# A change to a kernel

A Trainium2 kernel in Tile. Each change is traced through the code before it is run; then its result is given, and at the end why.

## The inputs

From the reference program:

~~~python
D_MODEL = 1024
BATCH = 1
SEQ = 512
DEPTH = 2
N_A_LAYERS = DEPTH // 2
N_B_LAYERS = DEPTH - N_A_LAYERS
HEAD_DIM = 64
MIX_WIDTH = D_MODEL
MEM_HEADS = 4
MEM_WIDTH = MEM_HEADS * HEAD_DIM
MAIN_WIDTH = MIX_WIDTH - MEM_WIDTH
CHUNK = 128
A_GROUPS = 6
A_GROUP_DIM = MAIN_WIDTH // A_GROUPS
FOX_HEADS = MAIN_WIDTH // HEAD_DIM
Q_BLOCK = 128
N_MEM = 256
D_FF = -(-8 * D_MODEL // (3 * 256)) * 256
RMS_EPS = 1e-6
LN_EPS = 1e-5
FORGET_BIAS = 4.0
kernel_name = "yoco_gmlp_fox_memory_hybrid"
_drawn_inputs = setup_inputs
def setup_inputs(seed: int = 0) -> dict:
    key = jax.random.key(seed)
    ks = jax.random.split(key, 24)
    f32 = jnp.float32
    def dense(k, shape, fan_in):
        return jax.random.normal(k, shape, f32) * (fan_in ** -0.5)
    def gain(k, shape):
        return 1.0 + 0.05 * jax.random.normal(k, shape, f32)
    x = jax.random.normal(ks[0], (BATCH, SEQ, D_MODEL), f32)
    mem = jax.random.normal(ks[1], (BATCH, N_MEM, D_MODEL), f32)
    w_shared_kv = jnp.concatenate([
        dense(ks[19], (D_MODEL, 2 * MAIN_WIDTH), D_MODEL),
        0.1 * dense(ks[20], (D_MODEL, FOX_HEADS), D_MODEL)], axis=-1)
    return {
        'x': x,
        'mem': mem,
        'ln_mix_pre': gain(ks[2], (DEPTH, D_MODEL)),
        'ln_mix_post': gain(ks[3], (DEPTH, D_MODEL)),
        'ln_ffn_pre': gain(ks[4], (DEPTH, D_MODEL)),
        'ln_ffn_post': gain(ks[5], (DEPTH, D_MODEL)),
        'ln_mem': gain(ks[6], (DEPTH, D_MODEL)),
        'w_mem_kv': dense(ks[7], (DEPTH, D_MODEL, 2 * MEM_WIDTH), D_MODEL),
        'w_out': dense(ks[8], (DEPTH, MIX_WIDTH, D_MODEL), MIX_WIDTH),
        'w_ffn_gate': dense(ks[9], (DEPTH, D_MODEL, D_FF), D_MODEL),
        'w_ffn_up': dense(ks[10], (DEPTH, D_MODEL, D_FF), D_MODEL),
        'w_ffn_down': dense(ks[11], (DEPTH, D_FF, D_MODEL), D_FF),
        'w_in_a': dense(ks[12], (N_A_LAYERS, D_MODEL, 2 * MAIN_WIDTH + MEM_WIDTH), D_MODEL),
        'w_spatial': dense(ks[13], (N_A_LAYERS, A_GROUPS, CHUNK, CHUNK), CHUNK),
        'b_spatial': 1.0 + 0.05 * jax.random.normal(ks[14], (N_A_LAYERS, A_GROUPS, CHUNK), f32),
        'ln_v_g': gain(ks[15], (N_A_LAYERS, MAIN_WIDTH)),
        'ln_v_b': 0.02 * jax.random.normal(ks[16], (N_A_LAYERS, MAIN_WIDTH), f32),
        'ln_shared': gain(ks[17], (D_MODEL,)),
        'w_shared_kv': w_shared_kv,
        'b_forget': FORGET_BIAS + 0.1 * jax.random.normal(ks[18], (FOX_HEADS,), f32),
        'w_in_b': dense(ks[21], (N_B_LAYERS, D_MODEL, MAIN_WIDTH + MEM_WIDTH), D_MODEL),
    }
def setup_inputs(seed=0):
    import zlib
    import numpy as np
    out = dict(_drawn_inputs(seed))
    spreads = {}
    factors = {'ln_mem': 5.18,
     'ln_v_b': 5.969,
     'b_forget': 28.472,
     'b_spatial': 2.788,
     'ln_v_g': 4.021,
     'ln_shared': 8.0}
    for name, (base, spread) in spreads.items():
        noise = np.random.default_rng([zlib.crc32(name.encode()), seed]).standard_normal(out[name].shape)
        drawn = base * np.exp(spread * noise) if base else spread * noise
        out[name] = jnp.asarray(drawn.astype(out[name].dtype))
    for name, factor in factors.items():
        out[name] = (out[name] * factor).astype(out[name].dtype)
    return out
~~~

## The kernel

This version passes the check below. Parts that the changes do not touch are left out, as marked.

~~~python
from contextlib import ExitStack
import concourse.bass as bass
import concourse.tile as tile
from concourse import mybir
from concourse._compat import with_exitstack
F32 = mybir.dt.float32
F32R = mybir.dt.float32r
BF16 = mybir.dt.bfloat16
AF = mybir.ActivationFunctionType
ALU = mybir.AluOpType
AX = mybir.AxisListType
PSUM = bass.MemoryType.PSUM
P = 128
T = 512
D = 1024
KT = 8
TB = T // P
NMEM = 256
MAIN = 768
NG = 6
HID = 22
HEADS = 12
MH = 4
RMS_EPS = 1e-6
LN_EPS = 1e-5
NEG = -1.0e30
G_MIX_PRE, G_MIX_POST, G_FFN_PRE, G_FFN_POST, G_MEM, G_SHARED = 0, 2, 4, 6, 8, 10
HALVES = ((0, 256), (256, 512))
FULL = (0, 512)
ORDER = (6, 7, 0, 1, 2, 3, 4, 5)
@with_exitstack
def hybrid(ctx: ExitStack, tc: tile.TileContext, i: dict, out: bass.AP):
    nc = tc.nc
    cp = ctx.enter_context(tc.tile_pool(name="const", bufs=1))
    ap = ctx.enter_context(tc.tile_pool(name="acts", bufs=36))
    yp = ctx.enter_context(tc.tile_pool(name="plain", bufs=12))
    tp = ctx.enter_context(tc.tile_pool(name="temps", bufs=4))
    wp = ctx.enter_context(tc.tile_pool(name="weights", bufs=4))
    sp = ctx.enter_context(tc.tile_pool(name="small", bufs=8))
    pp = ctx.enter_context(tc.tile_pool(name="psum", bufs=3, space=PSUM))
    n_of = {}
    last_load, last_exp = [None], [None]
    def name(s):
        n_of[s] = n_of.get(s, 0) + 1
        return f"{s}_{n_of[s]}"
    def act(s, dt=F32R, shape=(P, T)):
        return ap.tile(list(shape), dt, tag="a", name=name(s))
    def plain(s, shape=(P, T), dt=F32):
        return yp.tile(list(shape), dt, tag="y", name=name(s))
    def prob(s, shape=(P, T)):
        return tp.tile(list(shape), F32, tag="p", name=name(s), bufs=6)
    def temp(s, shape=(P, T), tag="t", bufs=4, dt=F32):
        return tp.tile(list(shape), dt, tag=tag, name=name(s), bufs=bufs)
    def small(s, n=4, dt=F32):
        return sp.tile([P, n], dt, tag=f"s{n}", name=name(s))
    def ps(tag, shape=(P, T), s="ps"):
        return pp.tile(list(shape), F32, tag=tag, name=name(s), bufs=2 if tag == "tr" else 3)
    V, A, PE, G = nc.vector, nc.scalar, nc.tensor, nc.gpsimd
    def zeros():
        t = plain("zeros", dt=BF16)
        V.memset(t, 0.0)
        return t
    def idle(n, t, behind=None):
        def run():
            o = ps("tr", s="idle")
            for _ in range(n):
                PE.matmul(o, t[:, :P], t, start=True, stop=True)
        if behind is None:
            return run()
        with tc.issue_after(behind.ins):
            run()
    zero = zeros()
    idle(10, zero)
    gains = cp.tile([P, 11 * 8 + 8], F32, name="gains")
    nc.scalar.dma_start(gains, i["gains"])
    def gain(block, k):
        c = block * KT + k
        return gains[:, c : c + 1]
    ident = cp.tile([P, P], F32, name="ident")
# ... lines 80 to 83 left out
    tri = cp.tile([P, T], F32R, name="tri")
    G.affine_select(out=tri, in_=tmp, pattern=[[1, T]], compare_op=ALU.is_ge,
                    fill=0.0, base=0, channel_multiplier=-1)
    ident_b = cp.tile([P, P], BF16, name="ident_b")
# ... lines 88 to 92 left out
    neg = cp.tile([P, P], BF16, name="neg")
    V.tensor_copy(neg, neg_f[:, :P])
    avg = cp.tile([P, 1], F32, name="avg")
    V.memset(avg, 1.0 / D)
    mhalf = cp.tile([P, 4], F32, name="mhalf")
    V.memset(mhalf, -0.5)
    rms_eps = cp.tile([P, 1], F32, name="rms_eps")
    V.memset(rms_eps, RMS_EPS)
    early = cp.tile([P, 1], F32, name="early")
    A.activation(early, avg, AF.Copy, scale=2.0)
    def pair_of_parts(n=512, aside=False):
        if aside:
            return act("whi"), act("wlo")
        return (wp.tile([P, 512], F32R, tag="hi", name=name("whi"), bufs=8)[:, :n],
                wp.tile([P, 512], F32R, tag="lo", name=name("wlo"), bufs=8)[:, :n])
    def cut(pair, w):
        return [(pair[0][:, d : d + w], pair[1][:, d : d + w]) for d in range(0, pair[0].shape[1], w)]
    def loaded(src):
        raw = wp.tile([P, 1024], F32, tag="raw", name=name("raw"), bufs=4)
        last_load[0] = nc.sync.dma_start(raw, src)
        return raw
    def prepared(src, shape, eng=None):
        raw = wp.tile([P, 1024], F32, tag="raw", name=name("raw"), bufs=4)
        n = shape[0] * shape[1]
        dst = raw[:, :n].rearrange("p (a b) -> p a b", a=src.shape[1]) if len(src.shape) == 3 else raw[:, :n]
        last_load[0] = nc.sync.dma_start(dst, src)
        return weight_parts(raw, shape, eng)
    def weight_parts(raw, shape, eng=None):
        n = shape[0] * shape[1]
        parts = []
        for d in range(0, n, 512):
            pair = pair_of_parts(min(512, n - d))
            split(raw[:, d : min(d + 512, n)], *pair, eng)
            parts += cut(pair, shape[1])
        return parts
    def moving_pair(src, aside=False):
        raw = wp.tile([P, 1024], F32, tag="raw", name=name("raw"), bufs=4)
        last_load[0] = nc.sync.dma_start(raw.rearrange("p (m c) -> p m c", m=4), src)
        four = raw.rearrange("p (m k c) -> p m k c", m=4, k=2)
        parts = []
        for x in range(2):
            hi, lo = (t.rearrange("p (m c) -> p m c", m=4) for t in pair_of_parts(aside=aside))
            split(four[:, :, x, :], hi, lo)
            parts.append((hi, lo))
        return parts
    def out_weights(layer, kp, dh, aside=False):
        return moving_pair(i["w_out"][layer, 4 * dh : 4 * dh + 4, :, 256 * kp : 256 * kp + 256]
                           .rearrange("m p c -> p m c"), aside)
    def down_weights(layer, k, dh, aside=False):
        return moving_pair(i["w_down"][layer, 4 * dh : 4 * dh + 4, :, k : k + 2, :]
                           .rearrange("m p k c -> p m (k c)"), aside)
    def token_products(o, x, w, tb, start, stop):
        c = slice(tb * P, (tb + 1) * P)
        return mm3(o.rearrange("p (m c) -> p m c", c=P), (x[0][:, c], x[1][:, c]), w, start, stop)
    def mm3(o, w, x, start, stop, more=False):
        PE.matmul(o, w[0], x[0], start=start, stop=False, skip_group_check=more)
        PE.matmul(o, w[0], x[1], start=False, stop=False, skip_group_check=more)
        return PE.matmul(o, w[1], x[0], start=False, stop=stop, skip_group_check=more)
    def group(ws, xs, cols, tags, nk=KT, what="ps", after={}, lag=0):
        c0, c1 = cols
        outs = [ps(t, (P, c1 - c0), s=what) for t in tags]
        def step(b, k):
            mm3(outs[b], ws[b][k], (xs[k][0][:, c0:c1], xs[k][1][:, c0:c1]), k == 0, k == nk - 1)
        last = len(ws) - 1
        for k in range(nk):
            for b in range(last):
                step(b, k)
            for x in range(0 if k == lag else k, k + 1) if k >= lag else ():
                step(last, x)
            if k in after:
                after[k]()
        return outs
    def queue(blocks):
        fs, loads = [], {}
        for load, some in blocks:
            loads.setdefault(max(len(fs) - 3, 0), []).append(load)
            fs += some
        def run(n):
            for f in (*loads.get(n, ()), fs[n]):
                f()
        return [lambda n=n: run(n) for n in range(len(fs))]
    def take(pieces, n):
        some = pieces[:n]
        del pieces[:n]
        return some
    def later(src_dst):
        with tc.issue_after(last_load[0].ins):
            for dst, src in src_dst:
                nc.sync.dma_start(dst, src)
    def split(src, hi, lo, eng=None):
        A.copy(hi, src)
        (eng or V).tensor_sub(lo, src, hi)
    def scaled_parts(src, g, hi, lo):
        A.activation(hi, src, AF.Copy, scale=g)
        V.scalar_tensor_tensor(out=lo, in0=src, scalar=g, in1=hi, op0=ALU.mult, op1=ALU.subtract)
    def broadcast(r4, tbs, o, c0):
        for tb in tbs:
            PE.matmul(o[:, tb * P - c0 : (tb + 1) * P - c0], r4[:, tb : tb + 1].to_broadcast([P, P]),
                      ident, start=True, stop=True)
    def rsqrt(dst, src, n):
        G.tensor_tensor(out=dst, in0=src, in1=mhalf[:, :n], op=ALU.pow)
    class Norm:
        def __init__(self, width=T):
            self.r4 = small("r4")
            self.acc, self.width = None, width
        def add(self, src):
            if self.acc is None:
                self.acc = temp("acc", tag="acc", bufs=2)
                A.activation(self.acc, src, AF.Square)
            else:
                sq = temp("sq")
                A.activation(sq, src, AF.Square)
                V.tensor_add(self.acc, self.acc, sq)
        def finish(self, cols):
            c0, c1 = cols
            tbs = range(c0 // P, c1 // P)
            t0, t1 = c0 // P, c1 // P
            st = ps("tr", (P, 4), s="st")
            for tb in tbs:
                some = self.sums(tb, cols)
                for n, sq in enumerate(some):
                    PE.matmul(st[:, tb : tb + 1], sq, avg, start=n == 0, stop=n == len(some) - 1)
            v = small("var")
            V.tensor_scalar_add(v[:, t0:t1], st[:, t0:t1], RMS_EPS)
            rsqrt(self.r4[:, t0:t1], v[:, t0:t1], t1 - t0)
        def sums(self, tb, cols):
            return [self.acc[:, c + tb * P : c + (tb + 1) * P] for c in range(0, T, self.width)]
        def spread(self, cols, dst=None):
            c0, c1 = cols
            rb = ps("tr", (P, c1 - c0), s="rb")
            broadcast(self.r4, range(c0 // P, c1 // P), rb, c0)
            if dst is None:
                return rb
            V.tensor_copy(dst[:, c0:c1], rb)
    class PairNorm(Norm):
        def __init__(self):
            self.r4 = small("r4")
            self.sq = {}
        def pair(self, j, cols):
            c0, c1 = cols
            self.sq[j, cols] = prob("sq", (P, 2, 256))
            A.activation(self.sq[j, cols], h[:, 2 * j : 2 * j + 2, c0:c1], AF.Square)
            if j:
                V.tensor_add(self.sq[0, cols], self.sq[0, cols], self.sq[j, cols])
        def sums(self, tb, cols):
            c = slice(tb * P - cols[0], (tb + 1) * P - cols[0])
            return [self.sq[0, cols][:, x, c] for x in range(2)]
    h = cp.tile([P, KT, T], F32, name="h")
    rbc = cp.tile([P, T], F32, name="rbc")
    def normed_parts(block, k, cols, hi, lo):
        c0, c1 = cols
        scaled_parts(h[:, k, c0:c1], gain(block, k), hi[:, c0:c1], lo[:, c0:c1])
    def parts(s):
        return [(act(f"{s}hi"), act(f"{s}lo")) for _ in range(KT)]
    mem_kv = []
    rmem = cp.tile([P, NMEM], F32, name="rmem")
    r4m = cp.tile([P, 2], F32, name="r4m")
    def load_mem():
        tiles = [plain("mem", (P, 2, NMEM)) for _ in range(KT // 2)]
        for k2, t in enumerate(tiles):
            nc.sync.dma_start(t, i["mem"][:, 2 * k2 : 2 * k2 + 2, :])
        return tiles
    def mem_sums(memt):
        norm = Norm(NMEM)
        for t in memt:
            norm.add(t.rearrange("p a b -> p (a b)"))
        return norm
    def rows(j):
        return slice(64 * j, 64 * j + 64), slice(64 - 64 * j, 128 - 64 * j)
    def stacked(f, cols, q, eng=None):
        c0, c1 = cols
        for j in range(2):
            own, other = rows(j)
            A.copy(q[j][own, c0:c1], f[own, c0:c1])
            (eng or V).tensor_sub(q[j][other, c0:c1], f[own, c0:c1], q[j][own, c0:c1])
    def mem_key_weights(layer):
        return [prepared(i["w_mem_k"][layer, m], (KT, P)) for m in range(2)]
    def mem_inputs(layer, memt):
        xs = []
        for k in range(KT):
            t = act("mparts", shape=(P, 2, NMEM))
            scaled_parts(memt[k // 2][:, k % 2, :], gain(G_MEM + layer, k), t[:, 0, :], t[:, 1, :])
            xs.append((t[:, 0, :], t[:, 1, :]))
        return xs
# ... lines 277 to 296 left out
            o = ps("mm", (P, 256), s="memv")
# ... lines 298 to 306 left out
    def store(src, mixed, m):
        mixed[m] = act("mixedhi"), act("mixedlo")
        split(src, *mixed[m])
    joined = {}
    def join(o, mixed, m, j):
        own, _ = rows(j)
        if j == 0:
            mixed[m] = act("mixedhi"), act("mixedlo")
            f = joined[m] = temp("f", tag="acc", bufs=2)
        else:
            f = temp("f")
        A.copy(f[:64, :], o[64:, :])
        V.tensor_add(joined[m][own, :], o[:64, :], f[:64, :])
        if j:
            return lambda: split(joined[m], *mixed[m])
    class Softmax:
        def __init__(self):
            self.nmx, self.sm = small("nmx"), small("sm")
            self.p, self.tr = {}, {}
        def weigh(self, tb, lg, p):
            c = slice(tb, tb + 1)
            V.reduce_max(out=self.nmx[:, c], in_=lg, axis=AX.X, negate=True)
            last_exp[0] = A.activation(p, lg, AF.Exp, bias=self.nmx[:, c], accum_out=self.sm[:, c])
            self.p[tb] = p
        def norm(self, tb):
            if tb % 2:
                return
            V.reciprocal(self.sm[:, tb : tb + 2], self.sm[:, tb : tb + 2])
            for x in (tb + 1, tb):
                V.tensor_scalar_mul(self.p[x], self.p[x], self.sm[:, x : x + 1])
        def turn(self, n, pieces):
            tr = ps("tr", s="tr")
            hi, lo = temp("pT", dt=F32R), temp("pT", dt=F32R)
            for at, src in enumerate(pieces):
                PE.transpose(tr[:, at * P : (at + 1) * P], src, ident)
            w = len(pieces) * P
            split(tr[:, :w], hi[:, :w], lo[:, :w])
            self.tr[n] = hi, lo
    class MemHead(Softmax):
        def __init__(self, layer, pr, j, q, dst):
            super().__init__()
            self.kv, self.pr, self.j, self.q, self.dst = mem_kv[layer], pr, j, q[pr], dst
            self.blocks = (0, 1)
        def logits(self, tb):
            if tb % 2:
                self.two = prob("mp", (P, 2, NMEM))
            lg = ps("lg", (P, NMEM), s="mlg")
            c = slice(tb * P, (tb + 1) * P)
            q, k = self.q[self.j], self.kv[0][2 * self.pr + self.j]
            PE.matmul(lg, q[:, c], k[:, 0, :], start=True, stop=False)
            PE.matmul(lg, q[:, c], k[:, 1, :], start=False, stop=True)
            self.weigh(tb, lg, self.two[:, tb % 2, :])
        def transpose(self, b):
            self.turn(b, [self.p[tb][:, b * P : (b + 1) * P] for tb in range(TB)])
        def values(self, b):
            if b == 0:
                self.o = ps("lg", s="mo")
            v = self.kv[1][b][:, 2 * self.pr + self.j, :, :].rearrange("p a b -> p (a b)")
            for n, part in enumerate(self.tr[b]):
                PE.matmul(self.o, v, part, start=(b, n) == (0, 0), stop=(b, n) == (1, 1))
            if b == 1:
                return join(self.o, self.dst, 6 + self.pr, self.j)
    class FoxHead(Softmax):
        TURNS = ((0,), (1, 3), (2,))
        def __init__(self, pr, j, vals, dst):
            super().__init__()
            self.pr, self.j, self.vals, self.dst = pr, j, vals, dst
            self.blocks = (0, 1, 2)
# ... lines 375 to 378 left out
            lg = ps("lg", s="lg")
# ... lines 380 to 388 left out
        def transpose(self, b):
            self.turn(b, [self.p[tb][:, sb * P : (sb + 1) * P] for sb in self.TURNS[b] for tb in range(sb, TB)])
        def values(self, b):
            if b == 0:
                self.o = ps("mm", s="o")
# ... lines 394 to 403 left out
    def attend(heads, before={}, between={}):
# ... lines 405 to 407 left out
        for n, u in enumerate(list(heads) + [None]):
# ... lines 409 to 412 left out
            for what in steps:
                x = int(what[1])
                if what[0] == "F":
                    for f in late + ahead[:1] + more[done : due[x]]:
                        f()
                    late, ahead = [], ahead[1:]
                    done = due[x]
                elif what[0] in "SN":
                    if u:
                        (u.logits if what[0] == "S" else u.norm)(x)
                elif r and x in r.blocks:
                    rest = (r.transpose if what[0] == "T" else r.values)(x)
                    if rest:
                        late.append(rest)
            assert not ahead
            r = u
        for f in late:
            f()
    def mem_heads(layer, q, mixed):
        heads = [MemHead(layer, pr, j, q, mixed) for pr in range(2) for j in range(2)]
        return heads
    def layer_a():
        a = parts("a")
        pre = Norm()
        wq, raws = ([], []), [wp.tile([P, 1024], F32, tag="raw", name=name("raw"), bufs=4) for _ in range(2)]
        def query_weights(m, c0, c1):
            last_load[0] = nc.sync.dma_start(raws[m][:, c0:c1], i["w_a_q"][m][:, c0:c1])
            for c in range(c0, c1, 512):
                pair = pair_of_parts()
                split(raws[m][:, c : c + 512], *pair)
                wq[m].extend(cut(pair, P))
        def tokens(k0, k1):
            nc.sync.dma_start(h[:, k0:k1, :], i["x"][:, k0:k1, :])
            for k in range(k0, k1):
                normed_parts(G_MIX_PRE, k, FULL, *a[k])
        query_weights(0, 0, 512)
        tokens(0, 1)
        query_weights(1, 0, 1024)
        tokens(1, 2)
        tokens(2, 4)
        query_weights(0, 512, 1024)
        tokens(4, 6)
        tokens(6, 8)
        vg = {}
        def value_block(j):
            w, o = [], []
            def load():
                for kh in range(2):
                    w.extend(prepared(i["w_a_v"][j, kh], (4, 256)))
            def piece(tk, kh):
                if kh == 0:
                    o.append(ps("mm", (P, 256), s="v"))
                c = slice(tk * P, (tk + 1) * P)
                for k in range(4 * kh, 4 * kh + 4):
                    mm3(o[tk], (a[k][0][:, c], a[k][1][:, c]), w[k], k == 0, k == KT - 1)
                if kh:
                    if tk % 2 == 0:
                        vg[j, tk // 2] = plain("vg", (P, 2, 256))
                    A.activation(vg[j, tk // 2][:, tk % 2, :], o[tk], AF.Copy, scale=pre.r4[:, tk : tk + 1])
            return load, [lambda tk=tk, kh=kh: piece(tk, kh) for tk in range(TB) for kh in range(2)]
        with tc.tile_pool(name="sgu", bufs=1) as lp:
            bsp = lp.tile([P, NG, P], F32, name="bsp")
            fill = queue([value_block(j) for j in range(3)])
            outs = [ps(t) for t in ("mm", "lg")]
            for k in range(KT):
                for o, w in zip(outs, wq):
                    end = mm3(o, w[k], a[k], k == 0, k == KT - 1)
                    if k == 0:
                        idle(2, zero, end)
            for f in take(fill, 1):
                f()
            for k in range(KT):
                pre.add(h[:, k, :])
            for cols in HALVES:
                pre.finish(cols)
            memt = load_mem()
            for f in take(fill, 1):
                f()
            for cols in HALVES:
                pre.spread(cols, rbc)
            qf = [plain("q") for _ in range(2)]
            for f, o in zip(qf, outs):
                V.scalar_tensor_tensor(out=f, in0=o, scalar=0.125, in1=rbc, op0=ALU.mult, op1=ALU.mult)
            norm = mem_sums(memt)
            for f in take(fill, 3):
                f()
            xs = mem_inputs(0, memt)
            wk = mem_key_weights(0)
            for f in take(fill, 2):
                f()
            norm.finish((0, NMEM))
            for f in take(fill, 1):
                f()
            norm.spread((0, NMEM), rmem)
            V.tensor_copy(r4m, norm.r4[:, :2])
            q = [(act("q"), act("q")) for _ in range(2)]
            for f, pair in zip(qf, q):
                stacked(f, FULL, pair)
            mem_kv.append(mem_project(0, xs, wk))
            mixed = [None] * KT
            attend(mem_heads(0, q, mixed), between={n: take(fill, c) for n, c in enumerate((4, 4, 4, 4))})
            with tc.issue_after(last_exp[0].ins):
                for vt in vg.values():
                    A.activation(vt, vt, AF.Gelu_apprx_tanh)
            vrows = lp.tile([2 * NG, P], F32, name="vrows")
            vcols = lp.tile([P, 2 * NG], F32, name="vcols")
# ... lines 519 to 521 left out
            wsf = wp.tile([P, 1024], F32, tag="raw", name="wsf", bufs=4)
            later([(wsf[:, :MAIN].rearrange("p (a b) -> p a b", a=NG), i["w_sp"])])
            G.affine_select(out=wsf[:, :MAIN].rearrange("p (a b) -> p a b", a=NG),
                            in_=wsf[:, :MAIN].rearrange("p (a b) -> p a b", a=NG), pattern=[[0, NG], [1, P]],
                            compare_op=ALU.is_ge, fill=0.0, base=0, channel_multiplier=-1)
            us, vp = [], {}
            mv = lp.tile([P, TB, 2], F32, name="mv")
            rv = small("rv")
            wu = []
            def gate_inputs(m):
                while len(wu) < min(m + 2, NG):
                    wu.append(prepared(i["w_a_u"][len(wu)], (KT, P)))
                [o] = group([wu[m]], a, FULL, ["mm"])
                us.append(plain("u"))
                V.tensor_mul(us[m], o, rbc)
                A.activation(us[m], us[m], AF.Gelu_apprx_tanh)
            def stats():
                for tk in range(TB):
                    st = sp.tile([P, 3, 6], F32, tag="bn", name=name("bn"))
                    for j in range(3):
                        V.bn_stats(out=st[:, j, :], in_=vg[j, tk // 2][:, tk % 2, :])
                    V.bn_aggr(out=mv[:, tk, :], in_=st)
                V.tensor_scalar_add(rv, mv[:, :, 1], LN_EPS)
                rsqrt(rv, rv, 4)
            def normed(j):
                for tp2 in range(2):
                    vt = vg[j, tp2]
                    for n in range(2):
                        tk = 2 * tp2 + n
                        V.tensor_scalar(out=vt[:, n, :], in0=vt[:, n, :], scalar1=mv[:, tk, 0:1],
                                        scalar2=rv[:, tk : tk + 1], op0=ALU.subtract, op1=ALU.mult)
                    hi, lo = act("vhi", shape=(P, 2, 256)), act("vlo", shape=(P, 2, 256))
                    split(vt, hi, lo)
                    vp[j, tp2] = (hi, lo)
            def spatial(g):
                o = ps("mm", (P, TB, P), s="s")
# ... lines 558 to 579 left out
                o = ps("lg", (P, 384), s="rows")
# ... lines 581 to 600 left out
        return mix_tail(0, mixed, ys)
    def tail_of(xs, load, ys, eps=None, last=False):
        ws = {}
        nk = len(xs)
        ss, v, r = small("ss", 12), small("v"), small("r")
        def tail(tb, halfway=None):
            if not ws:
                for dh in range(2):
                    for kp in range(nk // 2):
                        ws[kp, dh] = load(kp, dh, dh == 1)
            c = slice(tb, tb + 1)
            final = last and tb == TB - 1
            two = small("two", 1) if final else None
            at = [(0, 0, 4), (1, 0, 2), (1, 2, 4)] if final else [(0, 0, 4), (1, 0, 4)]
            for n, (dh, m0, m1) in enumerate(at):
                if m0 == 0:
                    o = ps("lg" if dh else "mm", s="y")
                cols = slice(m0 * P, m1 * P)
                for k in range(nk):
                    w = [part[:, m0:m1, :] for part in ws[k // 2, dh][k % 2]]
                    end = token_products(o[:, cols], xs[k], w, tb, k == 0, k == nk - 1)
                y = ys[tb][dh][:, cols]
                V.tensor_add(y, o[:, cols], y)
                junk = temp("sq", (P, T), "sq", 3, BF16)
                one = ss[:, 3 * tb + n : 3 * tb + n + 1]
                A.activation(junk[:, cols], y, AF.Square, scale=1.0 / 32, accum_out=one)
                if n == len(at) - 1:
                    V.scalar_tensor_tensor(out=v[:, c], in0=one, scalar=run, in1=eps[:, c] if eps is not None else rms_eps,
                                           op0=ALU.add, op1=ALU.add)
                elif n:
                    V.tensor_add(two, run, one)
                    run = two
                else:
                    run = one
                if halfway and n == 0:
                    halfway()
            rsqrt(r[:, c], v[:, c], 1)
            if final:
                for m in (0, 2):
                    cols = slice(m * P, (m + 2) * P)
                    V.tensor_scalar_mul(ys[tb][1][:, cols], ys[tb][1][:, cols], r[:, c])
                    A.activation(ys[tb][0][:, cols], ys[tb][0][:, cols], AF.Copy, scale=r[:, c])
                return end
            for y in ys[tb]:
                A.activation(y, y, AF.Copy, scale=r[:, c])
        return tail, ys
    def turned(ys, k, tbs, out):
        for n, tb in enumerate(tbs):
            PE.transpose(out[:, n * P : (n + 1) * P], ys[tb][k // 4][:, k % 4 * P : (k % 4 + 1) * P], ident)
    def residual(o, k, cols, post):
        c0, c1 = cols
        V.scalar_tensor_tensor(out=h[:, k, c0:c1], in0=o, scalar=gain(post, k), in1=h[:, k, c0:c1],
                               op0=ALU.mult, op1=ALU.add)
    def out_part(layer, mixed):
        ys = [[None] * 2 for _ in range(TB)]
        def block(dh):
            w, o = [], []
            def load():
                for kp in range(2):
                    w.extend(out_weights(layer, kp, dh))
            def piece(tb, n):
                if n == 0:
                    o.append(ps("mm", s="y"))
                for k in range(2 * n, 2 * n + 2):
                    token_products(o[tb], mixed[ORDER[k]], w[k], tb, k == 0, k == 3)
                if n == 1:
                    ys[tb][dh] = plain("y")
                    A.copy(ys[tb][dh], o[tb])
            return load, [lambda tb=tb, n=n: piece(tb, n) for tb in range(TB) for n in range(2)]
        return ys, [block(dh) for dh in range(2)]
    def mix_tail(layer, mixed, ys):
        return tail_of([mixed[k] for k in ORDER[4:]], lambda kp, dh, aside: out_weights(layer, 2 + kp, dh, aside), ys)
    def boundary(phase, post, pre, nnorm, dst, block, evac, scaled=None):
        tail, ys = phase
        h0, h1 = HALVES
        xs = {} if scaled is not None else parts("xs")
        def turn(half, pairs):
            cols = HALVES[half]
            c0, c1 = cols
            for j in pairs:
                tr = ps("tr", s="yt")
                for x in range(2):
                    turned(ys, 2 * j + x, (2 * half, 2 * half + 1), tr[:, 256 * x : 256 * x + 256])
                for x in range(2):
                    residual(tr[:, 256 * x : 256 * x + 256], 2 * j + x, cols, post)
                    if scaled is None:
                        normed_parts(pre, 2 * j + x, cols, *xs[2 * j + x])
                if scaled is not None:
                    scaled[j, half] = plain("hs", (P, 2, 256))
                    for x in range(2):
                        A.activation(scaled[j, half][:, x, :], h[:, 2 * j + x, c0:c1], AF.Copy,
                                     scale=gain(pre, 2 * j + x))
                    xs[j, half] = pair_parts("xs", scaled[j, half])
                nnorm.pair(j, cols)
        def inputs(half):
            if scaled is not None:
                return [tuple(t[:, k % 2, :] for t in xs[k // 2, half]) for k in range(KT)]
            c0, c1 = HALVES[half]
            return [tuple(t[:, c0:c1] for t in xs[k]) for k in range(KT)]
        for tb in range(3):
            tail(tb)
        turn(0, range(2))
        tail(3, lambda: turn(0, (2,)))
        turn(0, (3,))
        ws = [block(n) for n in range(4)]
        outs = group(ws, inputs(0), h0, ["mm", "lg"] * 2, lag=4,
                     after={3: lambda: turn(1, range(2)), 5: lambda: turn(1, range(2, 4))})
        nnorm.finish(h0)
        nnorm.spread(h0, dst)
        evac(outs, h0)
        outs = group(ws[:2], inputs(1), h0, ["mm", "lg"])
        nnorm.finish(h1)
        outs += group(ws[2:], inputs(1), h0, ["mm", "lg"])
        def close():
            nnorm.spread(h1, dst)
            evac(outs, h1)
        return xs, close
    def pair_parts(s, src, room=None):
        hi, lo = room or [act(f"{s}{n}", shape=(P, 2, 256)) for n in ("hi", "lo")]
        split(src, hi, lo)
        return hi, lo
    def combined(xs, scaled, xp):
        t3, d2, t4 = [], [], []
        for j in range(2):
            b11, b12, b21, b22 = (scaled[x] for x in ((j, 0), (j, 1), (j + 2, 0), (j + 2, 1)))
            V.tensor_sub(b11, b11, b12)
            V.tensor_sub(b12, b22, b12)
            t3.append(pair_parts("t3", b12))
            V.scalar_tensor_tensor(out=b22, in0=b11, scalar=-1.0, in1=b22, op0=ALU.mult, op1=ALU.subtract)
            d2.append(pair_parts("d2", b22))
            V.scalar_tensor_tensor(out=b21, in0=b22, scalar=-1.0, in1=b21, op0=ALU.mult, op1=ALU.subtract)
            t4.append(pair_parts("t4", b21, [xp.tile([P, 2, 256], F32R, tag="t4", name=name("t4")) for _ in range(2)]))
        def end():
            for j in range(2):
                split(scaled[j, 0], *xs[j, 1])
# ... lines 736 to 738 left out
    class Seven:
        def __init__(self, xs, src, tag, rows):
            self.xs, self.rows = xs, rows
            w1, w2 = loaded(src(0)), loaded(src(1))
            self.a = [w[:, d : d + 512] for w in (w1, w2) for d in (0, 512)]
            self.x, self.p = ps(tag, s="x"), ps(tag, (P, 256), s="a")
            self.q = ps(tag, (P, 256), s="e")
            self.s1, self.s2 = prob("s1"), prob("s2")
        def parts(self, src):
            pair = pair_of_parts()
            split(src, *pair)
            return pair
        def sums(self):
            a11, a12, a21, a22 = self.a
            self.s3 = temp("s3")
            V.tensor_add(self.s3, a11, a21)
            self.w1 = self.parts(a11)
            V.tensor_add(a21, a21, a22)
            self.w2 = self.parts(a12)
            V.tensor_add(a11, a21, a11)
            V.tensor_add(a12, a11, a12)
        def product(self, o, w, n, more=False):
            for k, w in enumerate(cut(w, P)):
                mm3(o, w, self.xs[n][k], k == 0 and not more, k == KT // 2 - 1, more)
        def run(self, what):
            a11, a12, a21, a22 = self.a
            left, right = (slice(*c) for c in HALVES)
            s1, s2 = self.s1, self.s2
            if what == 1:
                self.product(self.p, self.w1, 0)
                A.copy(s1[:, left], self.p)
            elif what == 2:
                self.product(self.x[:, left], self.w2, 2)
            elif what == 3:
                self.product(self.x[:, right], self.parts(a12), 5)
            elif what == 4:
                self.product(self.q, self.parts(a22), 4, True)
            elif what == 5:
                self.product(self.p, self.parts(a21), 6, True)
                A.copy(s1[:, right], self.p)
            elif what == 6:
                self.product(self.p, self.parts(a11), 3, True)
                A.copy(s2[:, left], self.p)
            else:
                self.product(self.q, self.parts(self.s3), 1)
                A.copy(s2[:, right], self.q)
        def end(self):
            left, right = (slice(*c) for c in HALVES)
            s1, s2 = self.s1, self.s2
            V.tensor_add(s2[:, left], self.q, s2[:, left])
            V.tensor_add(s2[:, right], self.p, s2[:, right])
            self.rows(1, s2)
            V.tensor_add(s1, self.x, s1)
            self.rows(0, s1)
    def sevens(pair, plain_first):
        if not plain_first:
            for make in pair:
                u = make()
                u.sums()
                for n in (1, 7, 2, 6, 4, 3, 5):
                    u.run(n)
                u.end()
            return
        us = []
        for make in pair:
            us.append(make())
            us[-1].sums()
            for n in (1, 2, 3):
                us[-1].run(n)
        for some in ((7, 6), (4, 5)):
            for u in us:
                for n in some:
                    u.run(n)
        for u in us:
            u.end()
    def feed_forward(layer, phase, xp, meanwhile=None):
        nnorm = PairNorm()
        rb = rbc
        groups = ((2, 8), (8, 14), (14, 18), (18, 22))
        def hidden(gate, up, f, cols):
            c0, c1 = cols
            n = c1 - c0
            gr = temp("gr")
            V.tensor_mul(gr[:, :n], gate, rb[:, c0:c1])
            s = temp("silu")
            A.activation(s[:, :n], gr[:, :n], AF.Silu)
            ff = temp("f")
            V.tensor_mul(ff[:, :n], up, s[:, :n])
            split(ff[:, :n], f[0][:, c0:c1], f[1][:, c0:c1])
        gates = [None, None]
        def gate_rows(row, g):
            V.tensor_mul(g, g, rb)
            A.activation(g, g, AF.Silu, scale=-1.0 if row else 1.0)
            gates[row] = g
        def up_rows(row, u, fs):
            if row:
                V.scalar_tensor_tensor(out=u, in0=u, scalar=-1.0, in1=gates[1], op0=ALU.mult, op1=ALU.mult)
            else:
                V.tensor_mul(u, u, gates[0])
            split(u, *fs[len(fs) - 2 + row])
        fs = [(act("fhi"), act("flo")) for _ in range(2)]
        def first(n):
            return prepared(i["w_up" if n % 2 else "w_gate"][layer, n // 2], (KT, P))
        def evac_first(outs, cols):
            for m in range(2):
                hidden(outs[2 * m], outs[2 * m + 1], fs[m], cols)
# ... lines 845 to 851 left out
        for tb in range(TB):
            for dh in range(2):
                o = ps("lg" if dh else "mm", s="y")
# ... lines 855 to 877 left out
                outs = [ps("mm" if tb < 2 else "lg", s="y") for tb in range(TB)]
# ... lines 879 to 886 left out
    def layer_b(phase, fp):
# ... lines 888 to 891 left out
        def queries(m, o, cols):
            c0, c1 = cols
            f = qs[m] if m < 6 else temp("q")
            V.scalar_tensor_tensor(out=f[:, c0:c1], in0=o, scalar=0.125, in1=rbc[:, c0:c1],
                                   op0=ALU.mult, op1=ALU.mult)
            if m >= 6:
                stacked(f, cols, qm[m - 6])
        first = (6, 7, 0, 1)
        def evac_first(outs, cols):
            for m, o in zip(first, outs):
                queries(m, o, cols)
# ... lines 903 to 910 left out
        split_vals = [fp.tile([P, TB, 2, 2, 64], F32R, name=f"vals{n}") for n in range(2)]
# ... lines 912 to 917 left out
            def load():
                w.extend(prepared(i["w_k"][m], (KT, P)))
            def piece(n):
                if n == 0:
                    o.append(ps("mm", s="k"))
                for k in range(2 * n, 2 * n + 2):
                    mm3(o[0], w[k], s_act[k], k == 0, k == KT - 1)
                if n == 3:
                    keys.append(act("k", F32))
                    V.tensor_mul(keys[m], o[0], rbc)
            return load, [lambda n=n: piece(n) for n in range(4)]
        def value_block(j):
            w, o = [], []
            def load():
                for kh in range(2):
                    w.extend(prepared(i["w_v"][j, kh], (4, 256)))
            def piece(tk, kh):
                if kh == 0:
                    o.append(ps("mm", (P, 256), s="v"))
                c = slice(tk * P, (tk + 1) * P)
                for k in range(4 * kh, 4 * kh + 4):
                    mm3(o[tk], (s_act[k][0][:, c], s_act[k][1][:, c]), w[k], k == 0, k == KT - 1)
                if kh:
                    if tk % 2 == 0:
                        vals[j, tk // 2] = plain("vf", (P, 2, 256))
                    V.tensor_scalar_mul(vals[j, tk // 2][:, tk % 2, :], o[tk], r4b[:, tk : tk + 1])
            return load, [lambda tk=tk, kh=kh: piece(tk, kh) for tk in range(TB) for kh in range(2)]
        fill = queue([value_block(0), key_block(0), key_block(1), value_block(1), key_block(2), key_block(3),
                      value_block(2), key_block(4), key_block(5)])
        wf = wp.tile([P, KT, HEADS], F32, tag="wf", name="wf", bufs=1)
        wfs = wp.tile([P, KT, 2, HEADS], F32R, tag="wfs", name="wfs", bufs=1)
        later([(wf, i["w_f"])])
        split(wf, wfs[:, :, 0, :], wfs[:, :, 1, :])
        o = ps("mm", s="f")
# ... lines 952 to 959 left out
        for tb in range(TB):
            PE.transpose(zt[:, tb, :, :].rearrange("p a b -> p (a b)"), zr[:n2, tb * P : (tb + 1) * P], ident[:n2, :n2])
        bf = cp.tile([P, HEADS], F32, name="bf")
        later([(bf, i["b_f"].partition_broadcast(P))])
        def fsmall(s, dt=F32):
            return sp.tile([P, TB, HEADS], dt, tag="fs", name=name(s), bufs=10)
# ... lines 966 to 968 left out
        for tb in range(TB):
# ... lines 970 to 973 left out
        A.activation(e, az, AF.Exp, scale=-1.0)
        V.tensor_scalar_add(w1, e, 1.0)
        A.activation(l1, w1, AF.Ln)
        V.scalar_tensor_tensor(out=c1_, in0=w1, scalar=-1.0, in1=e, op0=ALU.add, op1=ALU.subtract)
# ... lines 978 to 981 left out
        V.scalar_tensor_tensor(out=lf, in0=z, scalar=0.0, in1=l1, op0=ALU.min, op1=ALU.subtract)
# ... lines 983 to 986 left out
        cs = ps("mm", s="cs")
        for tb in range(TB):
# ... lines 989 to 992 left out
        cc = tp.tile([P, T], F32R, tag="acc", name="cc", bufs=2)
# ... lines 994 to 996 left out
        A.activation(nh, ch, AF.Copy, scale=-1.0)
# ... lines 998 to 1002 left out
        def pair_split(pr):
            pair["q"], pair["k"] = pair_of_parts(), pair_of_parts()
            split(qs[pr], *pair["q"])
            split(keys[pr], *pair["k"])
        def head_parts(u, n):
            own, other = rows(u.j)
            qc, kc = qcs[n % 2], kcs[n % 2]
            u.parts = qa, qc, ka, kc = act("qa"), qc, act("ka"), kc
            (qh, ql), (kh, kl) = pair["q"], pair["k"]
            for dst, src in ((qa[own, :], qh), (qa[other, :], ql), (ka[own, :], kh), (ka[other, :], kh),
                             (qc[:64, :], qh), (kc[:64, :], kl)):
                nc.sync.dma_start(dst.bitcast(F32), src[own, :].bitcast(F32))
            nc.sync.dma_start(qc[66:68, :].bitcast(F32), cc[n : n + 33 : 32, :].bitcast(F32))
            nc.sync.dma_start(kc[64:66, :].bitcast(F32), cc[64 + n : 64 + n + 33 : 32, :].bitcast(F32))
        heads, before = mem_heads(1, qm, mixed), {}
# ... lines 1018 to 1020 left out
            def values(u=u):
                for t2 in range(2):
                    src = vals[u.pr // 2, t2][:, :, (u.pr % 2) * P : (u.pr % 2 + 1) * P]
                    dst = u.vals[:, 2 * t2 : 2 * t2 + 2]
                    split(src.rearrange("p a (b c) -> p a b c", b=2), dst[:, :, :, 0, :], dst[:, :, :, 1, :])
# ... lines 1026 to 1028 left out
        ys, outs = out_part(1, mixed)
# ... lines 1030 to 1037 left out
    def memory():
        xs = mem_inputs(1, load_mem())
        yield
        mem_kv.append(mem_project(1, xs, mem_key_weights(1)))
        yield
    with tc.tile_pool(name="ffn0", bufs=4) as xp:
        phase = feed_forward(0, phase, xp, memory())
    with tc.tile_pool(name="fox", bufs=1) as fp:
        phase = layer_b(phase, fp)
    with tc.tile_pool(name="ffn1", bufs=4) as xp:
        tail, ys = feed_forward(1, phase, xp)
    def give(tb, order, queues=(nc.sync,)):
        c = (tb * P, (tb + 1) * P)
        for n, some in enumerate(order):
            tr = ps("tr", s="yt")
            for x, k in enumerate(some):
                turned(ys, k, (tb,), tr[:, x * P : (x + 1) * P])
            for x, k in enumerate(some):
                residual(tr[:, x * P : (x + 1) * P], k, c, G_FFN_POST + 1)
            k0, k1 = some[0], some[-1] + 1
            queues[n % len(queues)].dma_start(out[:, k0:k1, c[0] : c[1]], h[:, k0:k1, c[0] : c[1]])
    zero = zeros()
    for tb in range(TB):
        end = tail(tb)
# ... lines 1062 to 1065 left out
def _blocks(w):
    k, m = w.shape
    return w.reshape(k // P, P, m // P, P).transpose(2, 1, 0, 3)
def _moving(w):
    m = w.shape[1]
    return w.reshape(2, 4, P, m // 256, 256).transpose(3, 0, 2, 1, 4)
def kernel(**inputs):
# ... lines 1073 to 1108 left out
    aps = {n[3:]: nc.dram_tensor(n, a.shape, mybir.dt.from_np(a.dtype), kind="ExternalInput").ap()
           for n, a in arrays.items()}
    out = nc.dram_tensor("out", (P, KT, T), F32, kind="ExternalOutput").ap()
# ... lines 1112 to 1117 left out
~~~

## The check

Each version is built for the chip and then run in the instruction-level simulator with its race detector on. The run must end, and the outputs must be finite and agree with the reference within bounds. A version can fail by a data race, a semaphore race, a deadlock, NaN or inf, wrong values, a read of memory that it has not written, or a refusal by the build. The simulator fills memory that was never written with NaN and refuses most reads of bytes that still belong to an earlier tile. Tile gives a tile its slot at its first write; tiles of one tag take their slots in the order in which the code first writes them, while other ready work may be reordered; a deadlock over slots is found when the kernel is built.

## Change 1, to the kernel above

~~~diff
--- before.py
+++ after.py
@@ -1,4 +1,4 @@
-from contextlib import ExitStack
+from contextlib import ExitStack, contextmanager
 import concourse.bass as bass
 import concourse.tile as tile
 from concourse import mybir
@@ -39,7 +39,7 @@
     sp = ctx.enter_context(tc.tile_pool(name="small", bufs=8))
     pp = ctx.enter_context(tc.tile_pool(name="psum", bufs=3, space=PSUM))
     n_of = {}
-    last_load, last_exp = [None], [None]
+    last_load, last_exp, last_parts = [None], [None], [None, None]
     def name(s):
         n_of[s] = n_of.get(s, 0) + 1
         return f"{s}_{n_of[s]}"
@@ -180,15 +180,19 @@
             for dst, src in src_dst:
                 nc.sync.dma_start(dst, src)
     def split(src, hi, lo, eng=None):
-        A.copy(hi, src)
-        (eng or V).tensor_sub(lo, src, hi)
+        last_parts[:] = A.copy(hi, src), (eng or V).tensor_sub(lo, src, hi)
     def scaled_parts(src, g, hi, lo):
-        A.activation(hi, src, AF.Copy, scale=g)
-        V.scalar_tensor_tensor(out=lo, in0=src, scalar=g, in1=hi, op0=ALU.mult, op1=ALU.subtract)
+        last_parts[:] = (A.activation(hi, src, AF.Copy, scale=g),
+                         V.scalar_tensor_tensor(out=lo, in0=src, scalar=g, in1=hi, op0=ALU.mult, op1=ALU.subtract))
+    @contextmanager
+    def behind(some):
+        with ExitStack() as s:
+            for ins in some:
+                s.enter_context(tc.issue_after(ins.ins))
+            yield
     def broadcast(r4, tbs, o, c0):
         for tb in tbs:
-            PE.matmul(o[:, tb * P - c0 : (tb + 1) * P - c0], r4[:, tb : tb + 1].to_broadcast([P, P]),
-                      ident, start=True, stop=True)
+            PE.transpose(o[:, tb * P - c0 : (tb + 1) * P - c0], r4[:, tb : tb + 1].to_broadcast([P, P]), ident)
     def rsqrt(dst, src, n):
         G.tensor_tensor(out=dst, in0=src, in1=mhalf[:, :n], op=ALU.pow)
     class Norm:
@@ -232,11 +236,13 @@
             c0, c1 = cols
             self.sq[j, cols] = prob("sq", (P, 2, 256))
             A.activation(self.sq[j, cols], h[:, 2 * j : 2 * j + 2, c0:c1], AF.Square)
+            t = self.sq[0, cols]
             if j:
-                V.tensor_add(self.sq[0, cols], self.sq[0, cols], self.sq[j, cols])
+                V.tensor_add(t, t, self.sq[j, cols])
+            if j == KT // 2 - 1:
+                V.tensor_add(t[:, 0, :], t[:, 0, :], t[:, 1, :])
         def sums(self, tb, cols):
-            c = slice(tb * P - cols[0], (tb + 1) * P - cols[0])
-            return [self.sq[0, cols][:, x, c] for x in range(2)]
+            return [self.sq[0, cols][:, 0, tb * P - cols[0] : (tb + 1) * P - cols[0]]]
     h = cp.tile([P, KT, T], F32, name="h")
     rbc = cp.tile([P, T], F32, name="rbc")
     def normed_parts(block, k, cols, hi, lo):
@@ -453,6 +459,7 @@
         query_weights(0, 512, 1024)
         tokens(4, 6)
         tokens(6, 8)
+        last_a = tuple(last_parts)
         vg = {}
         def value_block(j):
             w, o = [], []
@@ -479,30 +486,26 @@
                     end = mm3(o, w[k], a[k], k == 0, k == KT - 1)
                     if k == 0:
                         idle(2, zero, end)
-            for f in take(fill, 1):
-                f()
-            for k in range(KT):
-                pre.add(h[:, k, :])
-            for cols in HALVES:
-                pre.finish(cols)
+            def pieces(n):
+                for f in take(fill, n):
+                    f()
+            with behind(last_a):
+                for k in range(KT):
+                    pre.add(h[:, k, :])
+            pieces(2)
+            pre.finish(FULL)
             memt = load_mem()
-            for f in take(fill, 1):
-                f()
-            for cols in HALVES:
-                pre.spread(cols, rbc)
+            pieces(2)
+            pre.spread(FULL, rbc)
             qf = [plain("q") for _ in range(2)]
             for f, o in zip(qf, outs):
                 V.scalar_tensor_tensor(out=f, in0=o, scalar=0.125, in1=rbc, op0=ALU.mult, op1=ALU.mult)
             norm = mem_sums(memt)
-            for f in take(fill, 3):
-                f()
+            pieces(1)
             xs = mem_inputs(0, memt)
             wk = mem_key_weights(0)
-            for f in take(fill, 2):
-                f()
             norm.finish((0, NMEM))
-            for f in take(fill, 1):
-                f()
+            pieces(3)
             norm.spread((0, NMEM), rmem)
             V.tensor_copy(r4m, norm.r4[:, :2])
             q = [(act("q"), act("q")) for _ in range(2)]
@@ -672,6 +675,7 @@
         return tail_of([mixed[k] for k in ORDER[4:]], lambda kp, dh, aside: out_weights(layer, 2 + kp, dh, aside), ys)
     def boundary(phase, post, pre, nnorm, dst, block, evac, scaled=None):
         tail, ys = phase
+        phase_parts = []
         h0, h1 = HALVES
         xs = {} if scaled is not None else parts("xs")
         def turn(half, pairs):
@@ -699,13 +703,15 @@
             return [tuple(t[:, c0:c1] for t in xs[k]) for k in range(KT)]
         for tb in range(3):
             tail(tb)
+            phase_parts = phase_parts or tuple(last_parts)
         turn(0, range(2))
         tail(3, lambda: turn(0, (2,)))
         turn(0, (3,))
-        ws = [block(n) for n in range(4)]
-        outs = group(ws, inputs(0), h0, ["mm", "lg"] * 2, lag=4,
-                     after={3: lambda: turn(1, range(2)), 5: lambda: turn(1, range(2, 4))})
-        nnorm.finish(h0)
+        with behind(phase_parts):
+            ws = [block(n) for n in range(4)]
+        outs = group(ws, inputs(0), h0, ["mm", "lg"] * 2, lag=3,
+                     after={3: lambda: turn(1, range(2)), 5: lambda: turn(1, range(2, 4)),
+                            6: lambda: nnorm.finish(h0)})
         nnorm.spread(h0, dst)
         evac(outs, h0)
         outs = group(ws[:2], inputs(1), h0, ["mm", "lg"])
@@ -788,13 +794,16 @@
             V.tensor_add(s2[:, left], self.q, s2[:, left])
             V.tensor_add(s2[:, right], self.p, s2[:, right])
             self.rows(1, s2)
-            V.tensor_add(s1, self.x, s1)
+            end = V.tensor_add(s1, self.x, s1)
             self.rows(0, s1)
+            ended[0] = end
+    ended = [None]
     def sevens(pair, plain_first):
         if not plain_first:
             for make in pair:
                 u = make()
-                u.sums()
+                with behind(ended):
+                    u.sums()
                 for n in (1, 7, 2, 6, 4, 3, 5):
                     u.run(n)
                 u.end()
~~~

### Trace

1. The hunks in order.
   - Imports: `contextmanager` is added.
   - State: `last_parts = [None, None]`.
   - `split` and `scaled_parts` record their ScalarE and VectorE instructions. `behind(some)` nests `tc.issue_after` over a list.
   - `broadcast`: `PE.matmul` against `ident` becomes `PE.transpose`, into tag `tr` PSUM.
   - `PairNorm`: the two halves of `sq[0, cols]` are added on VectorE at j == 3. `sums` returns one slice, not two.
   - `layer_a`: `last_a` is taken after `tokens(6, 8)`.
   - `layer_a`, start of the `sgu` block: `pre.add` goes behind `last_a`. The fill pieces are regrouped from 1, 1, 3, 2, 1 to 2, 2, 1, 3. `pre.finish` and `pre.spread` run once over `FULL`. The tiles touched include `pre.r4`, `rbc`, `vg` and the `mm` and `tr` banks.
   - `boundary`: `phase_parts`, blocks loaded behind it, `lag=3`, and `nnorm.finish(h0)` moved into `after[6]`.
   - `Seven.end` sets `ended[0]`. `sevens` runs `sums` behind `ended`.

2. Recorded instructions. Does `ins.ins` exist on what the engine calls return? The printed code already uses `last_exp[0].ins`, from `A.activation`, and `behind.ins`, from `PE.matmul`, so engine calls return such handles. In `idle`, the parameter `behind` shadows the new function only locally, and there it receives `end`, an instruction. `last_a` is read after `tokens(6, 8)` has called `scaled_parts` for k = 6 and 7, so both entries are real instructions: the ACTIVATE and the `scalar_tensor_tensor` of `a[7]`.

3. `broadcast`. Old value: `o[m, n] = sum_p r4[p] * ident[p, n] = r4[n]`. New value: the transpose of a matrix whose entry [p, m] is `r4[p]`, so `o[m, n] = r4[n]`. The two are equal. The Trainium skill's TensorE page gives a transpose as `in.T @ identity` and its output as going to PSUM. Input, identity and output are all F32 here. With `FULL`, c0 = 0 and four [128, 128] outputs fill 512 fp32 columns, which is 2 KiB, one bank. The columns are disjoint and nothing accumulates afterwards, so bits cleared by one of the four cannot harm another. This closes on values and space.

4. `PairNorm`. Is j == 3 always the last pair of its half? For half 0 the calls are `turn(0, range(2))`, then `turn(0, (2,))` in the halfway call, then `turn(0, (3,))`: j = 0, 1, 2, 3. For half 1, `after[3]` gives 0, 1 and `after[5]` gives 2, 3. At j = 3, `t` holds the sum of all four squares in [P, 2, 256], and the add folds slice 1 into slice 0. `sums` then reads [128, 128] of slice 0: for tb = 2 in h1 the columns are 0:128, for tb = 3 they are 128:256. The total is the same. `finish(h0)` at `after[6]` follows `turn(0, (3,))` in the code, so its data is written earlier.

5. `layer_a` regrouping: which pieces now run before `pre.finish`? `queue` gets three blocks of eight pieces. Loads land at index 0, max(8 - 3, 0) = 5, and 13. The piece list is `for tk in range(TB) for kh in range(2)`, so:
   - fs[0] is `piece(0, 0)`
   - fs[1] is `piece(0, 1)`
   - fs[2] is `piece(1, 0)`
   - fs[3] is `piece(1, 1)`

   Both schedules consume 8 before `attend`: 1 + 1 + 3 + 2 + 1 and 2 + 2 + 1 + 3. The 16 left suit the four 4s.

6. What does each piece read? With kh = 0 it allocates `o` in `mm` and issues k = 0 to 3. With kh = 1 it issues k = 4 to 7, and then runs
   `A.activation(vg[j, tk // 2][:, tk % 2, :], o[tk], AF.Copy, scale=pre.r4[:, tk : tk + 1])`.
   So a kh = 1 piece reads `pre.r4`, one [128, 1] pointer operand.

7. Who writes `pre.r4`? `pre = Norm()` executes `self.r4 = small("r4")`, which only creates the tile. `add` writes `self.acc` and `sq`, not `r4`. The only writer is `finish`: `rsqrt(self.r4[:, t0:t1], v[:, t0:t1], t1 - t0)` on GpSimd. `spread` only reads it.

8. Order by hand, old: `take(fill, 1)` ran fs[0], which does not read `r4`. `pre.finish` followed for both halves, writing columns 0:2 and 2:4. Then `take(fill, 1)` ran fs[1], which read column 0 after its write.
   Order by hand, new: `pre.add` for k = 0 to 7; then `pieces(2)` runs fs[0] and fs[1]; then `pre.finish(FULL)` writes `r4[:, 0:4]`. fs[1] therefore issues the ACTIVATE with `scale=pre.r4[:, 0:1]` before any instruction in the program has written that tile.

9. Could Tile repair this by ordering the ACTIVATE behind the later `rsqrt`? Tile tracks dependencies from the order in which the code traces accesses. A read traced before the write can only be a read that the write must follow, so no edge from `finish` to this ACTIVATE can arise. Could `r4` have been written under that name earlier? `pre` is local to `layer_a` and is created after `a = parts("a")`; the printed lines between hold no write of `pre.r4`. A tile gets its slot at its first write, so at fs[1] the tile has no slot of its own, and whatever bytes were read would not be its data. The suspicion stands as a read of a tile never written.

10. `pieces(2)` after `finish` runs fs[2] and fs[3], the latter reading column 1 after the write. Later kh = 1 pieces read valid columns too. Only the first token block of `vg[0, 0]` is affected.

11. `pre.add` behind `last_a`: ScalarE squares and VectorE adds are held behind the parts of `a[7]`. Those need only the x loads and `gains`, none of which needs a square, so no cycle shows.

12. `finish(FULL)`: tbs = 0 to 3, `st` is [P, 4], and `mhalf[:, :4]` matches `rsqrt` on four columns. Shapes agree.

13. `boundary`. `phase_parts` is taken after `tail(0)`, which loads `ws` through `moving_pair` and `split`, so the entries are real. With `lag=3`, the last block at k = 3 does x = 0 to 3 and then one k per trip to 7: every k once.

14. `sevens`. `ended` starts as `[None]`, and `None.ins` would raise if the first call had `plain_first` false. The calls are in left-out lines of `feed_forward`, so this is left undecided. A `plain_first` call sets it through `u.end()`.

15. Weighing. The certain fault is step 8: fs[1] reads `pre.r4` before `pre.finish` writes it, on every schedule, early in `layer_a`. If the tracing does not stop there, NaN from unwritten memory could spread through `vg`, but the read comes first. Step 14 is only possible. The forecast is a read of never-written memory.

Verdict before the run: it reads memory that it has not written, or goes out of bounds (chance of passing: 3 in 100).

### Result

The version read memory that it had not written, or went out of bounds.

~~~text
RuntimeError: Attempt to read data for sbuf tensor r4_1_134 (id: 38) accessed memory that's uninitialized
~~~

## Trying a fix

Step 8 found this fault: `r4_1_134` is `pre.r4`, the first `small("r4")`, named by the message as uninitialized. Only `fs[0]` may precede `pre.finish(FULL)`, so `pieces(2)` there must shrink by one. The piece moves to the next call, keeping four before `pre.spread`.

~~~diff
--- before.py
+++ after.py
@@ -493,8 +493,8 @@
                 for k in range(KT):
                     pre.add(h[:, k, :])
-            pieces(2)
+            pieces(1)
             pre.finish(FULL)
             memt = load_mem()
-            pieces(2)
+            pieces(3)
             pre.spread(FULL, rbc)
             qf = [plain("q") for _ in range(2)]
~~~

`fs[0]` reads no statistic, and `fs[1]` to `fs[3]` now follow the `rsqrt` that fills all four columns. The calls take 1, 3, 1 and 3 pieces, still eight, so 16 remain for `attend`. The order of first writes returns to `memt` before `vg[0, 0]`, within 12 plain slots. The remaining risk is a second fault hidden by the early stop, in the changed `boundary`. A pass is likely. Chance of passing: 86 in 100.

The patched version passed the check.

The run confirms that moving one piece behind `pre.finish(FULL)` suffices, and the fault is cured: every `pre.r4` column now has its write traced before its reader. It does not prove the other hunks one by one, and the patched version was not run on a chip. It gives up the second filler piece of the change between `pre.add` and `pre.finish`. The feared second fault did not appear, and the printed lines show no other place to mend.

## Why change 1 failed

The rule is the one that the check applies: it refuses most reads of bytes that have not been written yet, and under Tile a write traced after an overlapping read comes after it; a [P, 1] scale of an ACTIVATE is such a read. The earlier kernel was protected by `take(fill, 1)`, which let only `piece(0, 0)` run before `finish`.

A chip would be harmed too (not run): token block 0 of `vg[0, 0]` would be scaled by leftover bytes, and nothing rescales it by the right factor later.

The trace in hindsight. Step 8 decided it by running the fill list by hand; steps 6 and 7 supply the reader and the only writer, and all three hold. Step 14 left open whether `ended = [None]` meets `None.ins`; it rested on left-out calls. The patched version keeps those lines unchanged, so its pass settles that this does not break the build. The same pass shows no fault in the simulator from the transpose in step 3, the folded squares in step 4, or the ordering edges and `lag=3` of steps 11 and 13, all of which it retains, though no run tested one of them alone.

To carry over. When filler work is regrouped around the step that produces a statistic, list the pieces by index and check whether any piece now placed before that step reads the statistic, for example as a scale in its PSUM evacuation.
